# A change to a kernel

A Trainium2 kernel in raw Bass. Each change is traced through the code before it is run; then its result is given, and at the end why.

## The inputs

From the reference program:

~~~python
D_MODEL = 1024
BATCH = 1
SEQ = 512
DEPTH = 1
DEC_BATCH = 1
DEC_SEQ = 32
PAST_LEN = 256
CHUNK = 64
N_META = 16
D_CONV = D_MODEL
CONV_K = 31
N_HEADS = 16
HEAD_DIM = D_MODEL // N_HEADS
D_ATTN = N_HEADS * HEAD_DIM
D_FF = 4 * D_MODEL
Q_BLOCK = 128
EPS = 1e-6
ATTN_SCALE = HEAD_DIM ** -0.5
OFF_Q = 2 * D_CONV
OFF_K = OFF_Q + D_ATTN
OFF_V = OFF_K + D_ATTN
OFF_G = OFF_V + D_ATTN
D_IN = OFF_G + 2 * D_MODEL
kernel_name = "stickbreak_conformer_hybrid_step"
_drawn_inputs = setup_inputs
def setup_inputs(seed: int = 0) -> dict:
    key = jax.random.key(seed)
    ks = jax.random.split(key, 20)
    nrm = jax.random.normal
    f32 = jnp.float32
    return {
        "x_prompt": nrm(ks[0], (BATCH, SEQ, D_MODEL), f32),
        "x_sample": nrm(ks[1], (DEC_BATCH, DEC_SEQ, D_MODEL), f32),
        "cache_k": nrm(ks[2], (DEPTH, DEC_BATCH, PAST_LEN, N_HEADS, HEAD_DIM), f32),
        "cache_v": nrm(ks[3], (DEPTH, DEC_BATCH, PAST_LEN, N_HEADS, HEAD_DIM), f32),
        "cache_conv": 0.5 * nrm(ks[4], (DEPTH, DEC_BATCH, CONV_K - 1, D_CONV), f32),
        "meta": nrm(ks[5], (N_META, D_MODEL), f32),
        "g_mix": 1.0 + 0.1 * nrm(ks[6], (DEPTH, D_MODEL), f32),
        "w_in": nrm(ks[7], (DEPTH, D_MODEL, D_IN), f32) * D_MODEL ** -0.5,
        "w_dw": nrm(ks[8], (DEPTH, CONV_K, D_CONV), f32) * CONV_K ** -0.5,
        "b_dw": 0.02 * nrm(ks[9], (DEPTH, D_CONV), f32),
        "g_ln_conv": 1.0 + 0.1 * nrm(ks[10], (DEPTH, D_CONV), f32),
        "b_ln_conv": 0.02 * nrm(ks[11], (DEPTH, D_CONV), f32),
        "w_pw2": nrm(ks[12], (DEPTH, D_CONV, D_MODEL), f32) * D_CONV ** -0.5,
        "w_out": nrm(ks[13], (DEPTH, D_MODEL, D_MODEL), f32) * D_MODEL ** -0.5,
        "g_mlp": 1.0 + 0.1 * nrm(ks[14], (DEPTH, D_MODEL), f32),
        "w_up": nrm(ks[15], (DEPTH, D_MODEL, D_FF), f32) * D_MODEL ** -0.5,
        "w_down": nrm(ks[16], (DEPTH, D_FF, D_MODEL), f32) * D_FF ** -0.5,
        "g_final": 1.0 + 0.1 * nrm(ks[17], (D_MODEL,), f32),
    }
def setup_inputs(seed=0):
    import zlib
    import numpy as np
    out = dict(_drawn_inputs(seed))
    spreads = {}
    factors = {'b_dw': 4.637, 'b_ln_conv': 8.0}
    for name, (base, spread) in spreads.items():
        noise = np.random.default_rng([zlib.crc32(name.encode()), seed]).standard_normal(out[name].shape)
        drawn = base * np.exp(spread * noise) if base else spread * noise
        out[name] = __import__('jax').numpy.asarray(drawn.astype(out[name].dtype))
    for name, factor in factors.items():
        out[name] = (out[name] * factor).astype(out[name].dtype)
    return out
~~~

## The kernel

This version passes the check below. Parts that the changes do not touch are left out, as marked.

~~~python
from contextlib import ExitStack
import concourse.bass as bass
from concourse import mybir
P = 128
ACT = mybir.ActivationFunctionType
ALU = mybir.AluOpType
F32 = mybir.dt.float32
F32R = mybir.dt.float32r
BF16 = mybir.dt.bfloat16
D = 1024
KC = D // P
HEADS, HD = 16, 64
META, SEQ, DEC = 16, 512, 32
PAST = 256
TAPS = 31
PAD = TAPS - 1
FF = 4 * D
EPS = 1e-6
TOK = META + SEQ + DEC
OUTTOK = SEQ + DEC
HALF, HALFO = TOK // 2, OUTTOK // 2
KEYS = 5 * P
# ... lines 23 to 25 left out
RING_LOOP, RING = 3, 4
# ... lines 27 to 29 left out
T_Q, T_K, T_KC, T_V, T_VT, T_A, T_B, T_G = range(8)
# ... lines 31 to 37 left out
KT = [(0, 0, 512, 0), (1, 0, 400, 112), (2, 0, 272, 240), (2, 304, 144, 368)]
LAST, N_LAST = (1, 400), META + DEC
# ... lines 40 to 44 left out
BACK = ((2 * P, P), (3 * P, P), (0, P), (P, P), (SEQ, DEC))
LAST_GROUP = N_GROUPS - 1
def build(nc, x_prompt, x_sample, cache_k, cache_v, cache_conv, meta, g_mix, w_in, w_dw, b_dw,
# ... lines 48 to 65 left out
    with ExitStack() as ctx:
        def sb(name, shape, dt=F32, where=ctx):
            return where.enter_context(nc.sbuf_tensor(name, shape, dt))
        def sem(name):
            return ctx.enter_context(nc.semaphore(name))
        w_raw = sb("w_raw", [P, RING, KC, P])
        w_hi = sb("w_hi", [P, RING, KC, P], F32R)
        w_lo = sb("w_lo", [P, RING, KC, P], F32R)
        xT = sb("xT", [P, KC, TOK])
        r_hi = sb("r_hi", [P, KC, TOK], F32R)
        r_lo = sb("r_lo", [P, KC, TOK], F32R)
# ... lines 77 to 80 left out
        negones = sb("negones", [P, P], F32R)
# ... lines 82 to 85 left out
        cw = sb("cw", [P, KC, PAD + TAPS])
# ... lines 87 to 90 left out
        k_both = sb("k_both", [P, 2, TOK], F32R, where=keys)
        q_low = sb("q_low", [P, 2, OUTTOK], F32R, where=keys)
        keys.close()
        n32 = sb("n32", [P, 2, TOK])
        rstd = sb("rstd", [P, TOK])
# ... lines 96 to 108 stand in the diff
        late = ExitStack()
        u_hi = sb("u_hi", [P, KC, OUTTOK], F32R, where=late)
        u_lo = sb("u_lo", [P, KC, OUTTOK], F32R, where=late)
        late.close()
        mid = ExitStack()
# ... lines 114 to 121 left out
        cw_rows = sb("cw_rows", [PAD + TAPS, D], where=start)
# ... lines 123 to 126 left out
        q_end = sb("q_end", [P, 2, META + DEC], where=loop)
        ckT = sb("ckT", [P, 2 * P], where=loop)
        a_sb = sb("a_sb", [P, TOK], where=loop)
        gate_b = sb("gate_b", [P, TOK], where=loop)
        sp = sb("sp", [P, 3, 512], where=loop)
# ... lines 132 to 134 left out
        heads2 = (sp, ez)
        kT = sb("kT", [P, KEYS], where=loop)
# ... lines 137 to 142 left out
        CONV_COLS = CTX_S + DEC - META - PAD
        conv_in = sb("conv_in", [P, CTX_S + DEC], where=loop)
        acc = sb("acc", [P, 2, CONV_COLS], where=loop)
        cw_cur = sb("cw_cur", [P, PAD + TAPS], where=loop)
# ... lines 147 to 160 left out
        dense = ctx.enter_context(nc.psum_tensor("dense", [P, 2, 2, 512], F32))
        z = ctx.enter_context(nc.psum_tensor("z", [P, 4, 512], F32))
        pv = z[:, 3]
        rstd_x = z[:, 2:4].rearrange("p a c -> p (a c)")[:, 0:TOK]
# ... lines 165 to 173 left out
        tile_done = sem("tile_done")
# ... lines 175 to 179 left out
        sums_step, sums_done, sumshi_done = sem("sums_step"), sem("sums_done"), sem("sumshi_done")
        eps_set, mean_kept = sem("eps_set"), sem("mean_kept")
        ln_step, rstd_done = sem("ln_step"), sem("rstd_done")
        n32_done, nhi_done, r_ready = sem("n32_done"), sem("nhi_done"), sem("r_ready")
        cur_done = sem("cur_done")
        qhi_done, khi_done = sem("qhi_done"), sem("khi_done")
        q_doubled = sem("q_doubled")
        a_kept, gb_abs, gb_exp, gb_ln, gb_log, gb_done = (sem(n) for n in ("a_kept", "gb_abs", "gb_exp", "gb_ln", "gb_log", "gb_done"))
        ga_abs, ga_exp, ga_ln, ga_log, ga_done = (sem(n) for n in ("ga_abs", "ga_exp", "ga_ln", "ga_log", "ga_done"))
        glu_done, tap_done, y_done = sem("glu_done"), sem("tap_done"), sem("y_done")
        q_kept, ckT_kept, k_kept, v_kept = sem("q_kept"), sem("ckT_kept"), sem("k_kept"), sem("v_kept")
        vtok_kept, ktok_kept, glutok_kept = sem("vtok_kept"), sem("ktok_kept"), sem("glutok_kept")
        z_scored, abs_done, exp_done, log_done = sem("z_scored"), sem("abs_done"), sem("exp_done"), sem("log_done")
        sp_done, sphi_done, splo_done = sem("sp_done"), sem("sphi_done"), sem("splo_done")
        cum_done, prob_done, pv_done = sem("cum_done"), sem("prob_done"), sem("pv_done")
        mix_s_done, mix_done, gates_done = sem("mix_s_done"), sem("mix_done"), sem("gates_done")
        kv_out = sem("kv_out")
        sumy_done, mean_done, centred, ysq_done, ssum_done = (sem(n) for n in ("sumy_done", "mean_done", "centred", "ysq_done", "ssum_done"))
        var_done, u_done, silu_done, s_ready = (sem(n) for n in ("var_done", "u_done", "silu_done", "s_ready"))
# ... lines 199 to 206 left out
        def tile(i, t):
            return X_TILES + LOOP_TILES * i + t
# ... lines 209 to 217 left out
        def psum2(slot, half):
            return dense[:, slot, :, 0:half]
        def cols2(ap, half):
            return ap.rearrange("p (h c) -> p h c", c=half)
# ... lines 222 to 224 left out
        def part_out(n, p):
            return dense[:, n % 2, n // 2, 0:PARTS[p][1]]
        def part_cols(p):
            return slice(PARTS[p][0], PARTS[p][0] + PARTS[p][1])
        block = ctx.enter_context(nc.Block())
        @block.sync
        def _(sync):
            for t, dst, src in ((4, x_tok[0:META, 4, :], xp[4 * P - META:SEQ]), (4, x_tok[META:META + DEC, 4, :], xs),
# ... lines 233 to 235 left out
                sync.dma_start(dst, src).then_inc(x_loaded[t], 16)
# ... lines 237 to 241 left out
            for a, b in ((0, 16), (16, TAPS)):
                sync.dma_start(cw_rows[PAD + a:PAD + b, :], w_dw[0, a:b]).then_inc(rows_loaded, 16)
            BASE = [2 * KC, 3 * KC, 4 * KC, 0, KC, 6 * KC]
            def loads(i, first):
                for u in range(LOOP_UNITS):
# ... lines 247 to 250 left out
                    sync.dma_start(w_raw[:, u % RING_LOOP], win_v[:, :, bass.ds(BASE[u] + i, 1), :].rearrange("p k n c -> p k (n c)")).then_inc(raw_loop[u], 16)
# ... lines 252 to 262 left out
            for n in range(4):
                if n < RING_LOOP:
                    sync.wait_ge(lo_done[n], 16 * LOOP_USES)
                if n == RING_LOOP:
                    sync.wait_ge(splo_done, 4 * HEADS)
                sync.dma_start(w_raw[:, n], win_v[:, :, 5 * KC + n, :]).then_inc(raw_loop[n] if n < RING_LOOP else raw_post[n], 16)
            def load_group(g, view):
                for n in range(4):
                    sync.wait_ge(lo_post, lows_of_post(g - 1, n))
                    sync.dma_start(w_raw[:, n], view(n)).then_inc(raw_post[n], 16)
            for n in range(4):
                sync.wait_ge(lo_done[n], LAST_LANDED[n])
                sync.dma_start(w_raw[:, n], win_v[:, :, 5 * KC + 4 + n, :]).then_inc(raw_post[n], 16)
# ... lines 276 to 293 left out
            sync.dma_start(y_sample[0], y_tok[0:DEC, 4, :]).then_inc(y_out, 16)
# ... lines 295 to 302 left out
        def _(pool):
# ... lines 304 to 308 left out
            pool.memset(kT[:, TOK + META:KEYS], 0.0).then_inc(zeroed, 1)
            pool.memset(vT[:, TOK + META:KEYS], 0.0).then_inc(zeroed, 1)
# ... lines 311 to 337 left out
            def low(u, s):
                pool.wait_ge(hi_done, u + 1)
                pool.dma_start(w_lo[:, s].bitcast(F32), w_raw[:, s], accum_op=ALU.add).then_inc(lo_done[s], 16)
            for s in range(RING_LOOP):
                pool.wait_ge(hi_done, s + 1)
                for part_ in range(LOW_PARTS):
                    ks = slice(part_ * KC // LOW_PARTS, (part_ + 1) * KC // LOW_PARTS)
                    pool.tensor_tensor(w_lo[:, s, ks], w_raw[:, s, ks], w_hi[:, s, ks].bitcast(F32), ALU.subtract).then_inc(lo_first[s], 1)
# ... lines 346 to 349 left out
            def low_post(g, n):
                pool.wait_ge(hi_done, N_LOOP + RING * g + n + 1)
                pool.tensor_tensor(w_lo[:, n], w_raw[:, n], w_hi[:, n].bitcast(F32), ALU.subtract).then_inc(lo_post, 1)
# ... lines 353 to 356 left out
        def _(pe):
            def claim(slot, n):
                pe.wait_ge(emptied[slot], n)
            def passes(wslot, out, m_hi, m_lo, c0, half, k):
                for n, (w, m) in enumerate(((w_hi, m_hi), (w_hi, m_lo), (w_lo, m_hi))):
# ... lines 362 to 365 left out
            def dense_unit(wslot, slot, m_hi, m_lo, c0, half, chunk_ready=None, out=None):
                for k in range(KC):
                    if chunk_ready is not None:
                        pe.wait_ge(chunk_ready[0], chunk_ready[1] + k)
                    mm = passes(wslot, dense[:, slot] if out is None else out, m_hi, m_lo, c0, half, k)
                mm.then_inc(tile_done, 1)
# ... lines 372 to 377 left out
            for j, t in enumerate(X_ORDER):
                n = P if t < 4 else META + DEC
# ... lines 380 to 382 left out
                for k in range(KC):
                    mm = nc.tensor.transpose(dense[:, j % 2, k // 4, (k % 4) * P:(k % 4) * P + n], x_tok[0:n, t, k * P:(k + 1) * P], ident[0:n, 0:n])
                mm.then_inc(tile_done, 1)
# ... lines 386 to 390 left out
            for t in range(X_TILES):
                n = P if t < 4 else META + DEC
# ... lines 393 to 398 left out
            pe.wait_ge(mats, 5)
            def scores(i, hh, first=False):
                if first and hh == 0:
                    pe.wait_ge(v_kept, 1)
                if hh == 0:
                    pe.wait_ge(ckT_kept, i + 1)
                    pe.wait_ge(q_kept, i + 1)
                    pe.wait_ge(k_kept, i + 1)
                    pe.wait_ge(q_doubled, i + 1)
                def score(bank, off, keys, q0, q1):
                    return nc.tensor.matmul(z[:, bank, off:off + q1 - q0], keys, q_end[:, hh, q0 - SEQ + META:q1 - SEQ + META], start=False, stop=False, skip_group_check=True)
                def score_split(bank, off, j, q0):
                    for qp in (q_twice, q_low):
                        mm = nc.tensor.matmul(z[:, bank, off:off + SEQ - q0], k_both[:, hh, j * P:(j + 1) * P], qp[:, hh, q0:SEQ], start=False, stop=False, skip_group_check=True)
                    return mm
                def mask(bank, off, m, start=False):
                    nc.tensor.matmul(z[:, bank, off:off + m.shape[1]], ident_b[:], m, start=start, stop=False, skip_group_check=True)
                def masks_1():
                    mask(*KT[1][0:2], neg_diag[:], start=True)
                    mask(*LAST, neg_last[:])
                early = hh == 1 or first
                mask(0, 0, neg_diag[:, META:P], start=True)
                mask(*KT[2][0:2], neg_diag[:], start=True)
                mask(*KT[3][0:2], neg_diag[:])
# ... lines 423 to 427 left out
                for j in (2, 3):
                    bank, off, _, q0 = KT[j]
# ... lines 430 to 434 left out
                bank, off, _, q0 = KT[1]
                score_split(bank, off, 1, q0)
                score(*LAST, kT[:, 4 * P:5 * P], SEQ - META, OUTTOK).then_inc(z_scored, 1)
            def cumulate(head):
                pe.wait_ge(splo_done, 4 * head + 4)
                def add(m, dst, n, parts, src):
                    for part_ in parts:
                        mm = nc.tensor.matmul(z[:, dst[0], dst[1]:dst[1] + n], m[:], part_[src], start=False, stop=False, skip_group_check=True)
                    return mm
# ... lines 444 to 456 stand in the diff
                    twice = part_[:, LAST[0], LAST[1]:LAST[1] + N_LAST].unsqueeze(1).broadcast_to([P, 2, N_LAST])
                    nc.tensor.matmul(both, own_all[:], twice, start=False, stop=False, skip_group_check=True)
                summed(negones, (0, SEQ - n1), n1, S1)
                summed(negones, (1, n1 - n2), n2, S2).then_inc(cum_done, 1)
            def values(i, first=False):
                both = [(slice(hh * HD, (hh + 1) * HD), heads2[hh]) for hh in range(2)]
# ... lines 463 to 467 left out
                for n, (bank, off, cols, q0) in enumerate(KT):
                    for r, prob in both:
                        nc.tensor.matmul(pv[r, q0:SEQ], v_tok[:, n, r], prob[:, bank, off:off + cols], start=(n == 0), stop=False, skip_group_check=True)
                for r, prob in both:
                    nc.tensor.matmul(pv[r, SEQ - META:SEQ], v_tok[:, 4, r], prob[:, LAST[0], LAST[1]:LAST[1] + META], start=False, stop=True, skip_group_check=True)
                for n, ((bank, off), v) in enumerate(((S_CACHE0, cv_tok[:, 0]), (S_CACHE1, cv_tok[:, 1]), (S_OWN, v_tok[:, 4]))):
                    for r, prob in both:
                        mm = nc.tensor.matmul(z[r, 1, S_PV:S_PV + DEC], v[:, r], prob[:, bank, off:off + DEC], start=(n == 0), stop=(n == 2), skip_group_check=True)
                mm.then_inc(pv_done, 1)
            def turn_back(src, slot):
                for t in range(5):
                    mm = nc.tensor.transpose(dense[:, slot, t // 4, (t % 4) * P:(t % 4 + 1) * P], src[:, t * P:(t + 1) * P], ident[:])
                return mm
            def keys_back(i, slot):
                pe.wait_ge(glu_done, i + 1)
                turn_back(kT, slot)
                return nc.tensor.transpose(dense[0:92, slot, 1, P:2 * P], conv_in[:, CTX_CACHE - PAD:CTX_S + DEC], ident[:])
# ... lines 485 to 489 left out
            def turn(i, prev=None):
                first = prev is None
                def unit(u, slot, out_only=False, out=None):
# ... lines 493 to 496 left out
                    dense_unit(u % RING_LOOP, slot, r_hi, r_lo, META if out_only else 0, HALFO if out_only else HALF, out=out)
                if first:
                    for u in range(2):
                        claim(u, X_EMPTIED[u])
                    for k in range(KC):
# ... lines 502 to 504 left out
                        last_q = passes(0, dense[:, 0], r_hi, r_lo, META, HALFO, k)
                        if k == KC - 1:
                            last_q.then_inc(tile_done, 1)
                        if k % (KC // LOW_PARTS) == 0:
                            pe.wait_ge(lo_first[1], k * LOW_PARTS // KC + 1)
                        last_k = passes(1, dense[:, 1], r_hi, r_lo, 0, HALF, k)
                    last_k.then_inc(tile_done, 1)
# ... lines 512 to 516 left out
                if first:
                    cache_keys(i, pv).then_inc(tile_done, 1)
                    unit(2, None, out=z[:, 0:2])
                else:
                    pe.wait_ge(q_kept, i + 1)
                    keys_back(prev, 0)
                    cache_keys(i, dense[:, 0, 1, 2 * P:4 * P]).then_inc(tile_done, 1)
                    cumulate(2 * i - 1)
                    pe.wait_ge(k_kept, i + 1)
                    unit(2, 1)
                    values(prev)
                scores(i, 0, first)
                if not first:
                    pe.wait_ge(ktok_kept, i)
                pe.wait_ge(v_kept, i + 1)
                turn_back(vT, 0).then_inc(tile_done, 1)
                unit(3, 1)
# ... lines 534 to 563 left out
            keys_back(KC - 1, 0).then_inc(tile_done, 1)
# ... lines 565 to 594 left out
            def back(f, tiles):
                for t, b in tiles:
                    first, rows = BACK[t]
                    src = xg7[:, first:first + rows] if f == KC - 1 else xT[:, f, META + first:META + first + rows]
                    mm = nc.tensor.transpose(bank(b, slice(0, rows), slice((f % 4) * P, (f % 4 + 1) * P)), src, ident[:])
                return mm
            def part_unit(n, p):
# ... lines 602 to 605 left out
                mm.then_inc(tile_done, 1)
# ... lines 607 to 682 left out
        def _(act):
            def high(s, raw_sem, raw_count, free_tile, negated=True):
                act.wait_ge(raw_sem, raw_count)
                if free_tile is not None:
                    act.wait_ge(tile_done, free_tile)
# ... lines 688 to 700 left out
            LAST_TOK = META + DEC
# ... lines 702 to 707 left out
            nc.scalar.activation(cw[:].rearrange("p k r -> p (k r)"), z[:, 0, 0:KC * 61], ACT.Copy).then_inc(rows_kept, 1)
            high(0, raw_loop[0], 16, None, negated=False)
            def inverse_root(psum_sem, count, step, cols, half):
                act.wait_ge(psum_sem, count)
                nc.scalar.activation(cols2(rstd[:, 0:cols], half), z[:, 0:2, 0:half], ACT.Ln, scale=1.0 / D, bias=eps_col[:, 0:1]).then_inc(ln_step, 1)
                act.wait_ge(ln_step, step)
                nc.scalar.activation(rstd[:, 0:cols], rstd[:, 0:cols], ACT.Exp, scale=-0.5).then_inc(rstd_done, 1)
            def split_high(n, cols, ready, ready_count, dst, done):
                act.wait_ge(ready, ready_count)
                nc.scalar.activation(dst, n32[:, n % 2, 0:cols], ACT.Copy).then_inc(done, 1)
            for k in range(KC):
                split_high(k, TOK, n32_done, k + 1, r_hi[:, k, :], nhi_done)
# ... lines 720 to 723 left out
            def log_sigmoid_parts(src, dst, half, tile_n, s_abs, s_exp, s_ln, count):
                act.wait_ge(tile_done, tile_n)
                nc.scalar.activation(cols2(dst, half), src, ACT.Abs).then_inc(s_abs, 1)
                act.wait_ge(s_abs, count)
                nc.scalar.activation(dst, dst, ACT.Exp, scale=-1.0).then_inc(s_exp, 1)
                act.wait_ge(s_exp, count)
                nc.scalar.activation(dst, dst, ACT.Ln, bias=1.0).then_inc(s_ln, 1)
            def softplus_logs(head, hh, between=None):
                ez = heads2[hh]
                def a(n):
                    b, c = BANKS[n], BANK_COLS[BANKS[n]]
                    act.wait_ge(z_scored, 3 * head + n + 1)
                    nc.scalar.activation(ez[:, b, 0:c], z[:, b, 0:c], ACT.Abs).then_inc(abs_done, 1)
                def e(n):
                    b, c = BANKS[n], BANK_COLS[BANKS[n]]
                    act.wait_ge(abs_done, 3 * head + n + 1)
                    nc.scalar.activation(ez[:, b, 0:c], ez[:, b, 0:c], ACT.Exp, scale=-1.0).then_inc(exp_done, 1)
                def l(n):
                    b, c = BANKS[n], BANK_COLS[BANKS[n]]
                    act.wait_ge(exp_done, 3 * head + n + 1)
                    nc.scalar.activation(ez[:, b, 0:c], ez[:, b, 0:c], ACT.Ln, bias=1.0).then_inc(log_done, 1)
                def h(n):
                    b, c = BANKS[n], BANK_COLS[BANKS[n]]
                    if b == S_OWN[0]:
                        act.wait_ge(fold_done, head + 1)
                    else:
                        act.wait_ge(sp_done, 3 * head + n + 1)
# ... lines 751 to 757 stand in the diff
                    step(n)
            def probabilities(head, hh):
                prob = heads2[hh]
                act.wait_ge(cum_done, head + 1)
                for b in BANKS:
                    c = BANK_COLS[b]
                    nc.scalar.activation(prob[:, b, 0:c], z[:, b, 0:c], ACT.Exp).then_inc(prob_done, 1)
            def rows_out(buf, prompt, sample, i):
# ... lines 766 to 768 left out
                act.dma_start(sample[:, n, :].rearrange("t n c -> t (n c)"), buf[META:META + DEC, 4, :]).then_inc(kv_out, 16)
            def unturn(tile_n, dst, slot):
                act.wait_ge(tile_done, tile_n)
                nc.scalar.activation(dst[:, 0:4, :].rearrange("p t c -> p (t c)"), dense[:, slot, 0, :], ACT.Copy)
                return nc.scalar.activation(dst[:, 4, :], dense[:, slot, 1, 0:P], ACT.Copy)
            def attn_gate(i):
                log_sigmoid_parts(psum2(1, HALFO), gate_a[:], HALFO, tile(i, T_G) + 1, ga_abs, ga_exp, ga_ln, i + 1)
# ... lines 776 to 778 left out
            def keys_kept(i, tile_n, slot):
                act.wait_ge(kv_out, 16 * (8 * i + 3))
                unturn(tile_n, k_tok, slot)
                nc.scalar.activation(glu_tok[:], dense[0:92, slot, 1, P:2 * P], ACT.Copy).then_inc(ktok_kept, 1)
# ... lines 783 to 787 left out
            def turn(i, prev=None):
# ... lines 789 to 792 left out
                act.wait_ge(tile_done, tile(i, T_Q) + 1)
                for hh, r in enumerate(HEAD_ROWS):
                    nc.scalar.activation(q_end[r, hh, :], dense[r, 0, 1, HALFO - META - DEC:HALFO], ACT.Copy, scale=HD ** -0.5)
                for hh, r in enumerate(HEAD_ROWS):
                    nc.scalar.activation(cols2(q_twice[r, hh, :], HALFO), dense[r, 0, :, 0:HALFO], ACT.Copy, scale=HD ** -0.5).then_inc(qhi_done, 1)
                act.wait_ge(tile_done, tile(i, T_K) + 1)
                for hh, r in enumerate(HEAD_ROWS):
                    nc.scalar.activation(cols2(k_both[r, hh, :], HALF), dense[r, 1, :, 0:HALF], ACT.Copy).then_inc(khi_done, 1)
                act.wait_ge(tile_done, tile(i, T_KC) + 1)
                nc.scalar.activation(ckT[:], pv[:, 0:2 * P] if first else dense[:, 0, 1, 2 * P:4 * P], ACT.Copy).then_inc(ckT_kept, 1)
                if not first:
                    keys_kept(prev, tile(i, T_KC) + 1, 0)
                    probabilities(2 * i - 1, 1)
                high_ahead(3)
                act.wait_ge(qhi_done, 2 * i + 2)
                for hh, (r, other) in enumerate(zip(HEAD_ROWS, reversed(HEAD_ROWS))):
                    mm = nc.scalar.activation(q_twice[other, hh, :], q_twice[r, hh, :].bitcast(F32), ACT.Copy)
# ... lines 810 to 821 left out
                act.wait_ge(tile_done, tile(i, T_A) + 1)
                nc.scalar.activation(cols2(a_sb[:], HALF), psum2(1, HALF), ACT.Copy).then_inc(a_kept, 1)
                high_ahead(6)
                log_sigmoid_parts(psum2(0, HALF), gate_b[:], HALF, tile(i, T_B) + 1, gb_abs, gb_exp, gb_ln, i + 1)
# ... lines 826 to 839 left out
            def post_group(g, body, last=False):
                for n in range(4):
                    if not (last and n >= 2):
                        high_post(g, n)
                    body(n)
            def gate_conv(f, func, tile_n=None):
                act.wait_ge(tile_done, tile_n or FIRST_POST + f + 1)
                nc.scalar.activation(cols2(gate_c[:, f, :], HALFO), psum2(f % 2, HALFO), func).then_inc(emptied[f % 2], 1)
# ... lines 848 to 853 left out
            def silu(ks):
                for k in ks:
# ... lines 856 to 858 left out
                    nc.scalar.activation(s_hi[:, k, :], n32[:, k % 2, 0:OUTTOK], ACT.Copy).then_inc(nhi_done, 1)
# ... lines 860 to 892 left out
            def merge(g, f, n):
                act.wait_ge(m_done, f + 1)
                nc.scalar.activation(r_hi[:, bass.ds(f, 1), 0:OUTTOK].rearrange("p n c -> p (n c)"), n32[:, n % 2, 0:OUTTOK], ACT.Copy).then_inc(mhi_done, 1)
            post(2, 4, merge)
            act.preload_act_table_set("natural_log_exp_and_others")
            def out_squares(g, f, n):
# ... lines 899 to 901 left out
                nc.scalar.activation(s_hi[:, fs, :].rearrange("p n c -> p (n c)"), x_cur, ACT.Copy, scale=vecs[:, bass.ds(G_MLP * KC + f, 1)]).then_inc(uhi_done, 1)
# ... lines 903 to 905 left out
            def up(g, f, n, half):
# ... lines 907 to 911 left out
                nc.scalar.activation(hi[:, bass.ds(f - KC * half, 1), 0:OUTTOK].rearrange("p n c -> p (n c)"), n32[:, n % 2, 0:OUTTOK], ACT.Copy).then_inc(uhi_done, 1)
# ... lines 913 to 930 left out
            def half_back(t):
                act.wait_ge(turned, 1)
                rows = BACK[t][1]
                nc.scalar.activation(y_tok[0:rows, t, 0:D // 2], bank(t, slice(0, rows), slice(0, D // 2)), ACT.Copy).then_inc(half_kept, 1)
            for f in range(4):
# ... lines 936 to 941 left out
                nc.scalar.activation(xT[:, f, META:], xT[:, f, META:], ACT.Copy, scale=vec(G_FINAL, f)).then_inc(xg_done, 1)
            high_post(LAST_GROUP, 0)
            high_post(LAST_GROUP, 1)
            nc.scalar.activation(xg7, xT[:, KC - 1, META:], ACT.Copy, scale=vec(G_FINAL, KC - 1)).then_inc(xg_ahead, 1)
            def part_squares(n, p):
# ... lines 947 to 952 left out
                if n < 3:
                    act.wait_ge(x2sq_done, KC + 4 + 4 * p + n + 1)
                    nc.scalar.activation(x_cur, x_cur, ACT.Copy, scale=vec(G_FINAL, f)).then_inc(xg_done, 1)
# ... lines 956 to 968 left out
            def scale_new(t, b):
                rows = BACK[t][1]
                nc.scalar.activation(y_tok[0:rows, t, D // 2:], bank(b, slice(0, rows), slice(0, D // 2)), ACT.Copy, scale=rstd_tok[0:rows, t:t + 1]).then_inc(y_by_act, 1)
            def scale_kept(t):
                rows = BACK[t][1]
                nc.scalar.activation(y_tok[0:rows, t, 0:D // 2], y_tok[0:rows, t, 0:D // 2], ACT.Copy, scale=rstd_tok[0:rows, t:t + 1]).then_inc(y_by_act, 1)
# ... lines 975 to 993 left out
        def _(dve):
            nc.vector.memset(eps_col[:], EPS).then_inc(eps_set, 1)
            dve.wait_ge(zeroed, 4)
            for hh, other in enumerate(reversed(HEAD_ROWS)):
                nc.vector.tensor_copy(q_low[other, hh, :], sum_y[other, :])
            for j, t in enumerate(X_ORDER):
                n = P if t < 4 else META + DEC
                dve.wait_ge(tile_done, j + 1)
                nc.vector.tensor_copy(xT[:, :, t * P:t * P + n], dense[:, j % 2].rearrange("p h (k c) -> p (h k) c", c=P)[:, :, 0:n]).then_inc(emptied[j % 2], 1)
            dve.wait_ge(root_done, 1)
            for t in range(X_TILES):
                n = P if t < 4 else META + DEC
# ... lines 1006 to 1008 left out
            def normalise():
                for k in range(KC + 1):
# ... lines 1011 to 1014 left out
                    if k >= 1:
                        dve.wait_ge(nhi_done, k)
                        nc.vector.tensor_tensor(r_lo[:, k - 1, :], n32[:, (k - 1) % 2, :], r_hi[:, k - 1, :].bitcast(F32), ALU.subtract).then_inc(r_ready, 1)
# ... lines 1018 to 1022 left out
            for hh, other in enumerate(reversed(HEAD_ROWS)):
                nc.vector.memset(q_end[other, hh, :], 0.0)
            def conv(i, taps):
                for k in taps:
                    src, w, dst = conv_in[:, META + k:META + k + CONV_COLS], cw_cur[:, PAD + k:PAD + k + 1], acc[:, k % 2, :]
                    if k < 2:
                        nc.vector.tensor_scalar(dst, src, w, None, ALU.mult).then_inc(tap_done, 1)
                    else:
                        dve.wait_ge(tap_done, TAPS * i + k - 1)
                        nc.vector.scalar_tensor_tensor(dst, src, w, dst, ALU.mult, ALU.add).then_inc(tap_done, 1)
            def gate_mix(i):
# ... lines 1034 to 1036 left out
                nc.vector.tensor_tensor(mixed_cur[:, SEQ:], z[:, 1, S_PV:S_PV + DEC], gate_a[:, SEQ:], ALU.mult).then_inc(mix_s_done, 1)
                nc.vector.tensor_tensor(mixed_cur[:, 0:SEQ], pv[:], gate_a[:, 0:SEQ], ALU.mult).then_inc(mix_done, 1)
            def attn_gate(i):
                dve.wait_ge(ga_ln, i + 1)
                nc.vector.scalar_tensor_tensor(cols2(gate_a[:], HALFO), psum2(1, HALFO), 0.0, cols2(gate_a[:], HALFO), ALU.min, ALU.subtract).then_inc(ga_log, 1)
            def conv_end(i):
                y_cur = yconv[:, bass.ds(i, 1), :].rearrange("p n c -> p (n c)")
                dve.wait_ge(tap_done, TAPS * (i + 1))
                nc.vector.scalar_tensor_tensor(y_cur[:, 0:SEQ], acc[:, 0, 0:SEQ], bdw_cur[:, 0:1], acc[:, 1, 0:SEQ], ALU.add, ALU.add)
# ... lines 1046 to 1052 stand in the diff
                    if not first:
                        conv(prev, CONV[n])
                def softplus_sum(head, n, hh):
                    sp = heads2[hh]
                    b, c = BANKS[n], BANK_COLS[BANKS[n]]
                    dve.wait_ge(log_done, 3 * head + n + 1)
                    nc.vector.scalar_tensor_tensor(sp[:, b, 0:c], z[:, b, 0:c], 0.0, sp[:, b, 0:c], ALU.max, ALU.add).then_inc(sp_done, 1)
                def softplus_low(head, n, hh):
                    sp = heads2[hh]
                    b, c = BANKS[n], BANK_COLS[BANKS[n]]
                    dve.wait_ge(sphi_done, 3 * head + n + 1)
                    nc.vector.tensor_tensor(sp_lo[:, b, 0:c], sp[:, b, 0:c], sp_hi[:, b, 0:c].bitcast(F32), ALU.subtract).then_inc(splo_done, 1)
                n1, n2, n3 = (KT[j][2] for j in (1, 2, 3))
                o3 = KT[3][1]
                def tile_sums(head, hh):
                    sp = heads2[hh]
                    dve.wait_ge(sp_done, 3 * head + 3)
                    b0, o0 = S_CACHE0
                    b1, o1 = S_CACHE1
                    folded = sp[UPPER, S_OWN[0], S_OWN[1]:S_OWN[1] + DEC]
                    nc.vector.tensor_tensor(folded, sp[LOWER, b0, o0:o0 + DEC], sp[LOWER, b1, o1:o1 + DEC], ALU.add)
# ... lines 1074 to 1090 stand in the diff
                    nc.vector.tensor_copy(dst[:, TOK:TOK + META], src[:, 0, 0:META]).then_inc(kept, 1)
                for hh, r in enumerate(HEAD_ROWS):
# ... lines 1093 to 1119 stand in the diff
                nc.vector.tensor_copy(cw_cur[:], cw[:, n, :].rearrange("p n c -> p (n c)"))
                nc.vector.tensor_copy(bdw_cur[:], vecs[:, bass.ds(B_DW * KC + i, 1)])
                nc.vector.tensor_copy(conv_in[:, CTX_CACHE:CTX_S], cw[:, n, 0:PAD].rearrange("p n c -> p (n c)")).then_inc(cur_done, 1)
                dve.wait_ge(gb_ln, i + 1)
                nc.vector.scalar_tensor_tensor(cols2(gate_b[:], HALF), psum2(0, HALF), 0.0, cols2(gate_b[:], HALF), ALU.min, ALU.subtract).then_inc(gb_log, 1)
                dve.wait_ge(gb_done, i + 1)
                nc.vector.tensor_tensor(conv_in[:, PAD:CTX_CACHE], a_sb[:, 0:META + SEQ], gate_b[:, 0:META + SEQ], ALU.mult)
                nc.vector.tensor_tensor(conv_in[:, CTX_S:], a_sb[:, META + SEQ:], gate_b[:, META + SEQ:], ALU.mult).then_inc(glu_done, 1)
                dve.wait_ge(glu_done, i + 1)
                dve.wait_ge(cur_done, i + 1)
                conv(i, CONV[0])
                attn_gate(i)
# ... lines 1132 to 1139 stand in the diff
                sums_low(2 * i + 1)
# ... lines 1141 to 1147 stand in the diff
            nc.vector.memset(sum_sq[:], 0.0).then_inc(mean_kept, 1)
            dve.wait_ge(mean_done, 1)
            nc.vector.tensor_scalar(cols2(rstd[:, 0:OUTTOK], HALFO), z[:, 0:2, 0:HALFO], 1.0 / D, None, ALU.mult).then_inc(mean_kept, 1)
            dve.wait_ge(mean_kept, 2)
            for k in range(KC + 1):
                if k < KC:
                    nc.vector.tensor_tensor(yconv[:, k, :], yconv[:, k, :], rstd[:, 0:OUTTOK], ALU.subtract).then_inc(centred, 1)
                if k >= 1:
# ... lines 1156 to 1158 left out
                    nc.vector.tensor_tensor(sum_sq[:], sum_sq[:], part[:, (k - 1) % 2, :], ALU.add).then_inc(ssum_done, 1)
            dve.wait_ge(rstd_done, 1)
            for k in range(KC + 1):
                if k < KC:
                    nc.vector.scalar_tensor_tensor(yconv[:, k, :], yconv[:, k, :], vec(G_LN, k), rstd[:, 0:OUTTOK], ALU.mult, ALU.mult).then_inc(u_done, 1)
                if k >= 1:
                    dve.wait_ge(nhi_done, KC + k)
                    nc.vector.tensor_tensor(s_lo[:, k - 1, :], n32[:, (k - 1) % 2, 0:OUTTOK], s_hi[:, k - 1, :].bitcast(F32), ALU.subtract).then_inc(s_ready, 1)
            with dve.Fori(2, 4) as g:
                for n in range(4):
# ... lines 1169 to 1171 left out
                    dve.wait_ge(tile_done, FIRST_POST + 4 * g + n + 1)
                    if n == 0:
                        dve.wait_ge(gates_done, 4)
                    nc.vector.tensor_tensor(cols2(part[:, n % 2, :], HALFO), psum2(n % 2, HALFO), cols2(gate_c[:, fs, :].rearrange(flat), HALFO), ALU.mult)\
                        .then_inc(emptied[n % 2], 1)
                    dve.wait_ge(emptied[n % 2], emptied_at(g, n))
                    nc.vector.tensor_tensor(n32[:, n % 2, 0:OUTTOK], part[:, n % 2, :], mixed[:, fs, :].rearrange(flat), ALU.add).then_inc(m_done, 1)
                    dve.wait_ge(mhi_done, f + 1)
                    nc.vector.tensor_tensor(r_lo[:, fs, 0:OUTTOK].rearrange(flat), n32[:, n % 2, 0:OUTTOK], r_hi[:, fs, 0:OUTTOK].rearrange(flat).bitcast(F32), ALU.subtract)\
                        .then_inc(m_ready, 1)
            def residual(tile_n, slot, x_cur):
                dve.wait_ge(tile_done, tile_n)
                nc.vector.tensor_tensor(cols2(x_cur, HALFO), psum2(slot, HALFO), cols2(x_cur, HALFO), ALU.add).then_inc(emptied[slot], 1)
            def add_square(count):
                dve.wait_ge(x2sq_done, count)
                nc.vector.tensor_tensor(n32[:, 1, 0:OUTTOK], n32[:, 1, 0:OUTTOK], n32[:, 0, 0:OUTTOK], ALU.add).then_inc(x2sum_done, 1)
# ... lines 1188 to 1190 left out
            with dve.Fori(4, 6) as g:
                for n in range(4):
# ... lines 1193 to 1197 left out
                    nc.vector.scalar_tensor_tensor(s_lo[:, fs, :].rearrange("p n c -> p (n c)"), x_cur, vecs[:, bass.ds(G_MLP * KC + f, 1)],
                                                   s_hi[:, fs, :].rearrange("p n c -> p (n c)").bitcast(F32), ALU.mult, ALU.subtract).then_inc(h2_ready, 1)
                    add_square(f + 1)
            def up(g, g0, n, half):
# ... lines 1202 to 1204 left out
                dve.wait_ge(tile_done, tile_n)
# ... lines 1206 to 1210 left out
                nc.vector.tensor_tensor(lo[:, fs, 0:OUTTOK].rearrange("p n c -> p (n c)"), n32[:, n % 2, 0:OUTTOK],
                                        hi[:, fs, 0:OUTTOK].rearrange("p n c -> p (n c)").bitcast(F32), ALU.subtract).then_inc(u_ready, 1)
# ... lines 1213 to 1230 left out
            def part_residual(n, p):
                cols = part_cols(p)
                x_cur = xT[:, 4 + n, META + cols.start:META + cols.stop]
                dve.wait_ge(tile_done, FIRST_POST + 4 * LAST_GROUP + 4 * p + n + 1)
                nc.vector.tensor_tensor(x_cur, part_out(n, p), x_cur, ALU.add).then_inc(parts_kept, 1)
            def part_add(n, p):
                cols = part_cols(p)
                dve.wait_ge(x2sq_done, KC + 4 + 4 * p + n + 1)
                nc.vector.tensor_tensor(n32[:, 1, cols], n32[:, 1, cols], n32[:, 0, cols], ALU.add).then_inc(x2sum_done, 1)
            def last_scaled(p):
                cols = part_cols(p)
                nc.vector.scalar_tensor_tensor(xg7[:, cols], part_out(3, p), vec(G_FINAL, KC - 1), xg7[:, cols], ALU.mult, ALU.add).then_inc(xg_last, 1)
            def half_back(t, b):
                rows = BACK[t][1]
                nc.vector.tensor_copy(y_tok[0:rows, t, 0:D // 2], bank(b, slice(0, rows), slice(0, D // 2))).then_inc(half_kept, 1)
            def scale_new(t, b):
                rows = BACK[t][1]
                nc.vector.tensor_scalar(y_tok[0:rows, t, D // 2:], bank(b, slice(0, rows), slice(0, D // 2)), rstd_tok[0:rows, t:t + 1], None, ALU.mult).then_inc(y_by_dve, 1)
# ... lines 1249 to 1304 left out
~~~

## The check

Each version is built for the chip and then run in the instruction-level simulator with its race detector on. The run must end, and the outputs must be finite and agree with the reference within bounds. A version can fail by a data race, a semaphore race, a deadlock, NaN or inf, wrong values, a read of memory that it has not written, or a refusal by the build. The simulator fills memory that was never written with NaN and refuses most reads of bytes that still belong to an earlier tile.

## Change 1, to the kernel above

~~~diff
--- before.py
+++ after.py
@@ -96,13 +96,13 @@
         sum_sq = sb("sum_sq", [P, OUTTOK])
         HEAD_ROWS = (slice(0, HD), slice(HD, P))
         sq = n32[:].rearrange("p a c -> p (a c)")[:, 0:D]
-        S1, S2 = slice(0, 400), slice(400, 672)
-        SUMS = 672
+        S1, S2, S3 = slice(0, 400), slice(400, 672), slice(672, 848)
+        SUMS = 848
         LOWER, UPPER = slice(0, P // 2), slice(P // 2, P)
         cache_half = w_raw[:, RING_LOOP].rearrange("p k c -> p (k c)")[:, SUMS:SUMS + DEC]
         def ring_end(buf):
             return buf[:, RING_LOOP].rearrange("p k c -> p (k c)")[:, 0:SUMS]
-        sums, sums_hi, sums_lo = ring_end(w_raw), ring_end(w_hi), ring_end(w_lo)
+        sums, sums_both = ring_end(w_raw)[LOWER], ring_end(w_hi)
         def vec(n, k):
             return vecs[:, n * KC + k:n * KC + k + 1]
         G_MIX, B_DW, G_LN, B_LN, G_MLP, G_FINAL = range(6)
@@ -444,13 +444,13 @@
                 def own(m, dst, n, src):
                     return add(m, dst, n, (sp_hi, sp_lo), (slice(None), src[0], slice(src[1], src[1] + n)))
                 def summed(m, dst, n, src):
-                    return add(m, dst, n, (sums_hi, sums_lo), (slice(None), src))
+                    return add(m, dst, n, (sums_both,), (slice(None), src))
                 n1, n2, n3 = (KT[j][2] for j in (1, 2, 3))
                 own(tri, (0, 0), SEQ, (0, 0))
                 own(tri, (2, 0), BANK_COLS[2], (2, 0))
                 own(tri, (1, 0), n1, (1, 0))
                 own(own_own, LAST, N_LAST, LAST)
-                own(negones, (2, n2 - n3), n3 + DEC, KT[3][0:2])
+                summed(negones, (2, n2 - n3), n3 + DEC, S3)
                 apart = S_CACHE1[1] - S_CACHE0[1]
                 both = z[:, 2, BANK_COLS[2] - 2 * apart:BANK_COLS[2]].rearrange("p (a c) -> p a c", c=apart)[:, :, apart - N_LAST:apart]
                 for part_ in (sp_hi, sp_lo):
@@ -751,7 +751,7 @@
                     nc.scalar.activation(sp_hi[:, b, 0:c], ez[:, b, 0:c], ACT.Copy).then_inc(sphi_done, 1)
                 def hs(_):
                     act.wait_ge(sums_done, head + 1)
-                    nc.scalar.activation(sums_hi, sums, ACT.Copy).then_inc(sumshi_done, 1)
+                    nc.scalar.activation(sums_both[LOWER], sums, ACT.Copy).then_inc(sumshi_done, 1)
                 for step, n in ((a, 0), (a, 1), (e, 0), (a, 2), (e, 1), (l, 0), (e, 2), (l, 1), (l, 2), (h, 0), (h, 1), (h, 2), (hs, 0)):
                     if step is h and n == 0 and between is not None:
                         between()
@@ -1046,7 +1046,7 @@
                 nc.vector.scalar_tensor_tensor(y_cur[:, SEQ:], acc[:, 0, CONV_COLS - DEC:], bdw_cur[:, 0:1], acc[:, 1, CONV_COLS - DEC:], ALU.add, ALU.add).then_inc(y_done, 1)
                 dve.wait_ge(y_done, i + 1)
                 nc.vector.tensor_tensor(sum_y[:], sum_y[:], y_cur, ALU.add).then_inc(sumy_done, 1)
-            CONV = [range(a, b) for a, b in ((0, 8), (8, 11), (11, 12), (12, 13), (13, 16), (16, 24), (24, 27), (27, 28), (28, 29), (29, TAPS))]
+            CONV = [range(a, b) for a, b in ((0, 8), (8, 11), (11, 12), (12, 21), (21, 24), (24, 28), (28, 29), (29, TAPS))]
             def turn(i, prev=None):
                 first = prev is None
                 def conv_before(n):
@@ -1074,17 +1074,21 @@
                     nc.vector.tensor_tensor(cache_half[UPPER], sp[UPPER, b0, o0:o0 + DEC], sp[UPPER, b1, o1:o1 + DEC], ALU.add).then_inc(fold_step, 1)
                     dve.wait_ge(fold_step, head + 1)
                     nc.vector.tensor_tensor(folded, folded, cache_half[UPPER], ALU.add).then_inc(fold_done, 1)
-                    nc.vector.tensor_copy(sums[:, S2.start:S2.start + n2 - n3], sp[:, 2, 0:n2 - n3])
-                    nc.vector.tensor_tensor(sums[:, S2.stop - n3:S2.stop], sp[:, 2, n2 - n3:n2], sp[:, 2, o3:o3 + n3], ALU.add)
-                    nc.vector.tensor_copy(sums[:, 0:n1 - n2], sp[:, 1, 0:n1 - n2]).then_inc(sums_step, 1)
-                    dve.wait_ge(sums_step, 2 * head + 1)
+                    nc.vector.tensor_tensor(sums[:, S2], sp[LOWER, 2, 0:n2], sp[UPPER, 2, 0:n2], ALU.add)
+                    nc.vector.tensor_tensor(sums[:, S3], sp[LOWER, 2, o3:o3 + n3 + DEC], sp[UPPER, 2, o3:o3 + n3 + DEC], ALU.add)
+                    nc.vector.tensor_tensor(sums[:, S1], sp[LOWER, 1, 0:n1], sp[UPPER, 1, 0:n1], ALU.add).then_inc(sums_step, 1)
+                    dve.wait_ge(sums_step, 3 * head + 1)
                     last = sums[:, S2.stop - META:S2.stop]
-                    nc.vector.tensor_tensor(last, last, sp[:, 1, LAST[1]:LAST[1] + META], ALU.add).then_inc(sums_step, 1)
-                    dve.wait_ge(sums_step, 2 * head + 2)
-                    nc.vector.tensor_tensor(sums[:, n1 - n2:n1], sp[:, 1, n1 - n2:n1], sums[:, S2], ALU.add).then_inc(sums_done, 1)
+                    nc.vector.tensor_tensor(last, last, sp[LOWER, 1, LAST[1]:LAST[1] + META], ALU.add).then_inc(sums_step, 1)
+                    dve.wait_ge(sums_step, 3 * head + 2)
+                    ends = sums[:, S2.stop - n3:S2.stop]
+                    nc.vector.tensor_tensor(ends, ends, sums[:, S3.start:S3.start + n3], ALU.add).then_inc(sums_step, 1)
+                    dve.wait_ge(sums_step, 3 * head + 3)
+                    ends = sums[:, S1.stop - n2:S1.stop]
+                    nc.vector.tensor_tensor(ends, ends, sums[:, S2], ALU.add).then_inc(sums_done, 1)
                 def sums_low(head):
                     dve.wait_ge(sumshi_done, head + 1)
-                    nc.vector.tensor_tensor(sums_lo, sums, sums_hi.bitcast(F32), ALU.subtract).then_inc(splo_done, 1)
+                    nc.vector.tensor_tensor(sums_both[UPPER], sums, sums_both[LOWER].bitcast(F32), ALU.subtract).then_inc(splo_done, 1)
                 def keep_keys(t, src, dst, kept):
                     dve.wait_ge(tile_done, tile(i, t) + 1)
                     nc.vector.tensor_copy(cols2(dst[:, 0:TOK], HALF), src[:, :, 0:HALF])
@@ -1093,27 +1097,28 @@
                     dve.wait_ge(qhi_done, 2 * i + 1 + hh)
                     mm = nc.vector.scalar_tensor_tensor(cols2(q_low[r, hh, :], HALFO), dense[r, 0, :, 0:HALFO], HD ** -0.5, cols2(q_twice[r, hh, :].bitcast(F32), HALFO), ALU.mult, ALU.subtract)
                 mm.then_inc(q_kept, 1)
-                conv_before(4)
-                dve.wait_ge(khi_done, 2 * i + 2)
+                conv_before(2)
                 for hh, (r, other) in enumerate(zip(HEAD_ROWS, reversed(HEAD_ROWS))):
+                    dve.wait_ge(khi_done, 2 * i + 1 + hh)
                     nc.vector.tensor_tensor(cols2(k_both[other, hh, :], HALF), dense[r, 1, :, 0:HALF], cols2(k_both[r, hh, :].bitcast(F32), HALF), ALU.subtract)
                 dve.wait_ge(tile_done, tile(i, T_KC) + 1)
                 nc.vector.tensor_copy(cols2(kT[:, 0:TOK], HALF), psum2(1, HALF))
                 nc.vector.tensor_copy(kT[:, TOK:TOK + META], dense[:, 1, 0, 0:META]).then_inc(k_kept, 1)
-                conv_before(5)
+                conv_before(3)
                 keep_keys(T_V, z[:, 0:2] if first else dense[:, 1], vT, v_kept)
+                conv_before(4)
                 if not first:
                     gate_mix(prev)
-                conv_before(6)
+                conv_before(5)
                 for n in range(3):
                     softplus_sum(2 * i, n, 0)
-                    if n < 2:
-                        conv_before(7 + n)
+                    if n == 0:
+                        conv_before(6)
                 tile_sums(2 * i, 0)
                 for n in range(3):
                     softplus_low(2 * i, n, 0)
                 sums_low(2 * i)
-                conv_before(9)
+                conv_before(7)
                 if not first:
                     conv_end(prev)
                 n = bass.ds(i, 1)
@@ -1132,8 +1137,6 @@
                 conv(i, CONV[1])
                 for n in range(3):
                     softplus_sum(2 * i + 1, n, 1)
-                    if n < 2:
-                        conv(i, CONV[2 + n])
                 tile_sums(2 * i + 1, 1)
                 for n in range(3):
                     softplus_low(2 * i + 1, n, 1)
@@ -1141,7 +1144,7 @@
             turn(0)
             with dve.Fori(0, KC - 1) as before:
                 turn(before + 1, before)
-            for taps in CONV[4:]:
+            for taps in CONV[2:]:
                 conv(KC - 1, taps)
             conv_end(KC - 1)
             gate_mix(KC - 1)
~~~

### Trace

1. The diff, hunk by hunk.
 - Names: `S3 = slice(672, 848)`, `SUMS` goes from 672 to 848, `sums` becomes partitions 0-63 of columns 0:848 of `w_raw[:, 3]`, and `sums_both` is all partitions of columns 0:848 of `w_hi[:, 3]`; `sums_hi`/`sums_lo` go.
 - `cumulate`: `summed` uses `sums_both` alone; the `own(negones, ...)` into bank 2 becomes `summed(..., S3)`.
 - ACT `hs`: writes `sums_both[LOWER]`, increments `sumshi_done`.
 - `CONV`: ten ranges become eight.
 - `tile_sums`: three adds of `sp[LOWER, ...]` and `sp[UPPER, ...]`, then three chained adds; `sums_step` rises 3 per head.
 - `sums_low`: writes `sums_both[UPPER]`, increments `splo_done`.
 - `turn`: `khi_done` is waited per head half; the `conv_before` indices move.
 - After the loop: `CONV[2:]`.

2. Space and shape of the new names. A ring slot holds KC * P = 1024 columns. `sums` ends at 848 and `cache_half` takes 848:880, so both fit and stay disjoint. S1 is 400 = n1, S2 is 272 = n2, S3 is 176 = n3 + DEC = 144 + 32. The source of S3 is `sp[..., 2, 304:480]`, inside the 512 columns. No allocation grows.

3. Arithmetic of the folded operand. Does a single matmul pass with `negones` still give the full key sum? Partition p < 64 of `sums` holds rows p and p + 64 added. `sums_both[LOWER]` is its rounded part and `sums_both[UPPER]` the residue, `sums - sums_both[LOWER]`. Contraction over 128 partitions by -1 gives -(hi + lo) summed over 64 folded rows, which is the sum over 128 keys. Both halves are written before `splo_done` reaches 4*head+4, which `cumulate` awaits. This closes by that wait.

4. The chained adds. S2 starts as bank 2 columns 0:272. `last` adds the bank 1 columns 400:416 into its final 16. `ends` adds S3's first 144 into S2's last 144, then S2 is added to the last 272 of S1. This reproduces the old suffix sums: the old S2 was tile 2 plus tile 3 plus the last tile, the old S1 tile 1 plus S2. `last` adds only `sp[LOWER, 1, 400:416]`, so do upper rows of that tile matter? The last key tile holds 16 real prompt keys at rows 0-15. The rest of its META columns is left to `neg_last`, whose contents are left out. The fold into `sp[UPPER, S_OWN...]` touches DEC columns of the own-sample region. S_OWN's constant is also left out, so this stays unproven but without a printed fault.

5. Semaphore counts. `sums_step` per head: S1's add gives 3*head+1, `last` gives 3*head+2, the first `ends` gives 3*head+3. For head 0 the waits are 1, 2, 3; for head 7 they are 22, 23, 24; for head 15 they are 46, 47, 48. Each is met by the increment just before. S2 and S3 are written before the S1 add on the same Vector queue, which is strict FIFO, and the increment belongs to the later instruction. `fold_step` and `fold_done` keep one per head.

6. Reuse of the ring slot. Could DVE overwrite `sums_both[UPPER]` while PE still reads the earlier head? `sums_low` waits `sumshi_done` at head+1. In the printed `turn`, ACT's `probabilities(2 * i - 1, 1)` waits `cum_done` for the preceding head before that turn's later work, so the even-head `hs` follows it. The ordering for odd heads sits in left-out ACT lines; the LOWER half had the same PE reader and ACT writer as the old `sums_hi`, and the UPPER write is after that ACT write through `sumshi_done`. The reload of `w_raw[:, 3]` waits `splo_done` at 4 * HEADS, reached by the final `sums_low`, after its read of `sums`.

7. Legality of the new Vector operands. The existing fold adds `sp[LOWER, b0...]` with `sp[LOWER, b1...]`, both starting at partition 0, then `sp[UPPER...]` with `sp[UPPER...]`, both at 64, then `folded` with `cache_half[UPPER]`, both at 64. Only outputs move across halves. The new line reads:
 `nc.vector.tensor_tensor(sums[:, S2], sp[LOWER, 2, 0:n2], sp[UPPER, 2, 0:n2], ALU.add)`.
 `sp` here is `heads2[hh]`; for hh = 0 it is the `sb("sp", ...)` tensor, so both inputs are SBUF. in0 starts at partition 0 (quadrant 0) and in1 at partition 64 (quadrant 2). The Trainium skill's VectorE page (two Vector instructions with no wait between them) says the compiler back end compares the start partitions of a `tensor_tensor`'s SBUF inputs and refuses the instruction with NCC_IBIR297 when they differ. 0 and 64 differ. The S3 and S1 adds have the same form. No operand lies in PSUM, so no exemption is in sight. The same page also makes such an instruction the first half of a hang condition: S2's add reads quadrant 2 through the second read interface. The build refusal is met before that can matter.

8. Other new Vector operands. `sums_low` reads `sums` and `sums_both[LOWER]`, both at partition 0, and writes partition 64; the differing output is not part of that check. `last` and both `ends` read partition 0 twice. `k_both[other]` reads `dense[r]` from PSUM and `k_both[r]` from SBUF, only one SBUF input.

9. The split `khi_done` wait. For i = 0 the waits are 1 and 2. While DVE reads `dense[0:64, 1]`, ACT may read `dense[64:128, 1]` for hh = 1. These share banks but not quadrants, and the skill's PSUM page says different quadrants of one bank run clean. DVE writes `k_both[64:128, 0]`, ACT writes `k_both[64:128, 1]`: disjoint. Closed.

10. Convolution ranges. The current turn runs CONV[0] and CONV[1], taps 0-10. The next turn runs indices 2 to 7: 11, 12-20, 21-23, 24-27, 28, 29-30, before `conv_end(prev)`. All 31 taps run once in order, so `TAPS * i + k - 1` still matches: for k = 11, i = 0 the wait is 10, already reached. `CONV[2:]` finishes the last chunk before `conv_end(KC - 1)`.

11. Weighing. Counts, widths, tap order and the algebra hold as far as the printed lines show. The three adds joining `sp[LOWER]` with `sp[UPPER]` are not legal operand pairs for `tensor_tensor`, and this holds on every schedule since it is decided at build. A possible Vector hang from the same lines ranks second. The forecast is a refusal by the build.

Verdict before the run: the build refuses it (chance of passing: 6 in 100).

### Result

The version passed the check. It also gave the right result on a Trainium2 chip.

## Why change 1 passed

A near version failed with a data race:

~~~text
PsumBankConflict: PSUM bank conflict (core 0): DVE READ(dense) and the earlier Activation READ(dense) both use PSUM bank 2, partitions 0-31, and nothing orders them: the earlier instruction is Activation instruction #29 and engine DVE is only synchronized with Activation instructions through #27.
Prior Instruction I-4530 : ACT Activation out=[dt.float32@kT_set+560:[[640, 128], [1, 16]]] in=[dt.float32@dense_set+1024:[[2048, 128], [1, 16]], 0, 1, 0] func=ActivationFunctionType.Copy  update:S[kT_kept]++1
[cut]
~~~

From that version to this one (the hunks that bear on the fault; 8 others are left out):

~~~diff
--- before.py
+++ after.py
@@ -189,5 +189,4 @@
         glu_done, tap_done, y_done = sem("glu_done"), sem("tap_done"), sem("y_done")
         q_kept, ckT_kept, k_kept, v_kept = sem("q_kept"), sem("ckT_kept"), sem("k_kept"), sem("v_kept")
-        kT_kept = sem("kT_kept")
         vtok_kept, ktok_kept, glutok_kept = sem("vtok_kept"), sem("ktok_kept"), sem("glutok_kept")
         z_scored, abs_done, exp_done, log_done = sem("z_scored"), sem("abs_done"), sem("exp_done"), sem("log_done")
@@ -406,5 +405,4 @@
                     pe.wait_ge(q_kept, i + 1)
                     pe.wait_ge(k_kept, i + 1)
-                    pe.wait_ge(kT_kept, i + 1)
                     pe.wait_ge(q_doubled, i + 1)
                 def score(bank, off, keys, q0, q1):
@@ -526,5 +524,4 @@
                     cumulate(2 * i - 1)
                     pe.wait_ge(k_kept, i + 1)
-                    pe.wait_ge(kT_kept, i + 1)
                     unit(2, 1)
                     values(prev)
@@ -803,6 +800,4 @@
                     nc.scalar.activation(cols2(k_both[r, hh, :], HALF), dense[r, 1, :, 0:HALF], ACT.Copy).then_inc(khi_done, 1)
                 act.wait_ge(tile_done, tile(i, T_KC) + 1)
-                nc.scalar.activation(cols2(kT[:, 0:TOK], HALF), psum2(1, HALF), ACT.Copy)
-                nc.scalar.activation(kT[:, TOK:TOK + META], dense[:, 1, 0, 0:META], ACT.Copy).then_inc(kT_kept, 1)
                 nc.scalar.activation(ckT[:], pv[:, 0:2 * P] if first else dense[:, 0, 1, 2 * P:4 * P], ACT.Copy).then_inc(ckT_kept, 1)
                 if not first:
@@ -1099,23 +1098,26 @@
                     mm = nc.vector.scalar_tensor_tensor(cols2(q_low[r, hh, :], HALFO), dense[r, 0, :, 0:HALFO], HD ** -0.5, cols2(q_twice[r, hh, :].bitcast(F32), HALFO), ALU.mult, ALU.subtract)
                 mm.then_inc(q_kept, 1)
+                conv_before(2)
+                for hh, (r, other) in enumerate(zip(HEAD_ROWS, reversed(HEAD_ROWS))):
+                    dve.wait_ge(khi_done, 2 * i + 1 + hh)
+                    nc.vector.tensor_tensor(cols2(k_both[other, hh, :], HALF), dense[r, 1, :, 0:HALF], cols2(k_both[r, hh, :].bitcast(F32), HALF), ALU.subtract)
+                dve.wait_ge(tile_done, tile(i, T_KC) + 1)
+                nc.vector.tensor_copy(cols2(kT[:, 0:TOK], HALF), psum2(1, HALF))
+                nc.vector.tensor_copy(kT[:, TOK:TOK + META], dense[:, 1, 0, 0:META]).then_inc(k_kept, 1)
+                conv_before(3)
+                keep_keys(T_V, z[:, 0:2] if first else dense[:, 1], vT, v_kept)
                 conv_before(4)
-                dve.wait_ge(khi_done, 2 * i + 2)
-                for hh, (r, other) in enumerate(zip(HEAD_ROWS, reversed(HEAD_ROWS))):
-                    mm = nc.vector.tensor_tensor(cols2(k_both[other, hh, :], HALF), dense[r, 1, :, 0:HALF], cols2(k_both[r, hh, :].bitcast(F32), HALF), ALU.subtract)
-                mm.then_inc(k_kept, 1)
-                conv_before(5)
-                keep_keys(T_V, z[:, 0:2] if first else dense[:, 1], vT, v_kept)
                 if not first:
                     gate_mix(prev)
-                conv_before(6)
+                conv_before(5)
                 for n in range(3):
                     softplus_sum(2 * i, n, 0)
-                    if n < 2:
-                        conv_before(7 + n)
+                    if n == 0:
+                        conv_before(6)
                 tile_sums(2 * i, 0)
                 for n in range(3):
                     softplus_low(2 * i, n, 0)
                 sums_low(2 * i)
-                conv_before(9)
+                conv_before(7)
                 if not first:
                     conv_end(prev)
~~~

The easiest place to break is the PSUM read of `dense[:, 1]`, where Scalar and Vector take turns. The rule comes from both the message and the Trainium skill's PSUM page: two engines may not use one bank and quadrant at once, reads included.

In the near version ACT copied `kT` from `psum2(1, HALF)` and `dense[:, 1, 0, 0:META]` after its last `khi_done` increment. DVE waited only for `khi_done`, then read `dense[r, 1, :, 0:HALF]` for `k_both`. The message names ACT #29, updating `kT_kept`, with DVE synchronized through #27. #29 is the META copy and #27 is likely the second `khi_done` copy. The DVE side is likely the `k_both` subtraction.

Here DVE makes both `kT` copies itself, so `khi_done` covers ACT's last read of banks 2 and 3 before the next tile. The wait `dve.wait_ge(khi_done, 2 * i + 1 + hh)` is enough at both values. At 2i+1, DVE reads partitions 0-63 while ACT may read 64-127, which are other quadrants. At 2i+2 ACT has finished, before DVE reads all 128 partitions for `kT`. ACT's next copy, `ckT`, reads slot 0 or `pv`.

The folded sums also hold: hi and lo rows fill 128 partitions under `negones`.

The trace in hindsight. Step 7 failed. It took `sp[LOWER, 2, 0:n2], sp[UPPER, 2, 0:n2]` as a certain refusal, NCC_IBIR297. The VectorE page does state that refusal, but the version built, passed and ran correctly on a chip, so page and result disagree here.

Step 11 repeated that the three adds are not legal operand pairs and rested the forecast on it, so it was false too. Step 7 was right that such an add is the first half of the hang condition, but step 11's possible Vector hang was false under the same page's model. After the S2 add, `R` for SBUF is quadrant 0, and the S3 add has an input in quadrant 2, so it is held; so is the S1 add. After S1 comes `dve.wait_ge(sums_step, 3 * head + 1)`. No exposed successor remains, and the printed order showed it.

Step 4 left the dropped upper rows of `last` open. Printed constants narrow this: TOK + META = 576 is 64 keys into the last tile, so rows 64-127 are the padding zeroed by `pool.memset(kT[:, TOK + META:KEYS], 0.0)`. The mask that would null them is not printed.

Step 9 closed the split wait correctly but did not follow DVE to the full-width `kT` read.

To carry over. When a PSUM evacuation moves between engines, check for each bank and quadrant that the awaited increment follows the other engine's last read. For Vector inputs in different quadrants, apply the held rule to the very next instructions before forecasting a hang.
